# A change to a kernel

A Trainium2 kernel in raw Bass. Each change is traced through the code before it is run; then its result is given, and at the end why.

## The inputs

From the reference program:

~~~python
D_MODEL = 1024
BATCH = 1
SEQ = 256
DEPTH = 2
D_MIX = D_MODEL
D_RG = D_MIX // 2
RG_BLOCKS = 8
RG_BLOCK_W = D_RG // RG_BLOCKS
CONV_W = 4
RG_C = 8.0
GLA_HEADS = 4
GLA_VD = D_MIX - D_RG
GLA_KD = GLA_VD // 2
GLA_DK = GLA_KD // GLA_HEADS
GLA_DV = GLA_VD // GLA_HEADS
GLA_RANK = 16
GLA_TAU = 16.0
GLA_CHUNK = 64
D_IN = 2 * D_RG + 2 * GLA_KD + 2 * GLA_VD + GLA_RANK
D_FF = 2816
N_EXPERTS = 8
TOP_K = 2
N_DENSE = (DEPTH + 1) // 2
N_MOE = DEPTH // 2
EPS = 1e-6
CHUNK = 64
Q_BLOCK = 128
MLA_HEADS = 8
Q_LORA = 384
KV_LORA = 256
QK_NOPE = 64
QK_ROPE = 32
V_HEAD = 64
ROPE_THETA = 10000.0
MLSTM_HEADS = 8
MLSTM_HEAD_DIM = 64
MLSTM_W = MLSTM_HEADS * MLSTM_HEAD_DIM
MLSTM_CONV = 4
FFN_CONV = 3
MLA_W = MLA_HEADS * V_HEAD
IN_SIZES = (Q_LORA, KV_LORA, QK_ROPE,
            MLSTM_W, MLSTM_W, MLSTM_W, MLSTM_W,
            MLSTM_HEADS, MLSTM_HEADS,
            D_MODEL, D_MODEL)
IN_COLS = sum(IN_SIZES)
_drawn_inputs = setup_inputs
def setup_inputs(seed=0):
    out = dict(first_inputs(seed))
    for name, value in second_inputs(seed + 1).items():
        if name != "x":
            out[name + "_2"] = value
    return out
def setup_inputs(seed=0):
    import zlib
    import numpy as np
    out = dict(_drawn_inputs(seed))
    spreads = {}
    factors = {'rg_conv_b': 4.186,
     'rg_ba': 8.0,
     'rg_bx': 8.0,
     'gla_bg': 3.702,
     'gla_norm_g': 3.716,
     'norm_mix_w_2': 8.0,
     'q_norm_w_2': 8.0,
     'kv_norm_w_2': 8.0,
     'mlstm_conv_b_2': 64.0,
     'mlstm_head_norm_w_2': 8.0,
     'norm_ffn_w_2': 5.994,
     'ffn_conv_b_2': 6.382,
     'final_norm_w_2': 8.128}
    for name, (base, spread) in spreads.items():
        noise = np.random.default_rng([zlib.crc32(name.encode()), seed]).standard_normal(out[name].shape)
        drawn = base * np.exp(spread * noise) if base else spread * noise
        out[name] = __import__('jax').numpy.asarray(drawn.astype(out[name].dtype))
    for name, factor in factors.items():
        out[name] = (out[name] * factor).astype(out[name].dtype)
    return out
~~~

## The kernel

This version passes the check below. Parts that the changes do not touch are left out, as marked.

~~~python
from collections import Counter
from contextlib import ExitStack
import numpy as np
import concourse.bass as bass
from concourse import mybir
F32 = mybir.dt.float32
F32R = mybir.dt.float32r
I32 = mybir.dt.int32
U32 = mybir.dt.uint32
ALU = mybir.AluOpType
ACT = mybir.ActivationFunctionType
AX_X = mybir.AxisListType.X
P = 128
T = 256
TB = T // P
DM = 1024
KB = DM // P
EPS = 1e-6
DFF = 2816
EXPERTS = 8
# ... lines 21 to 27 stand in the diff
ADA_PER_LAYER = KB * ADA_SLOTS
ADA_AT = [1, 2, 1, 2] + [1] * 18
BIG_NEG = -1.0e30
ROPE_THETA = 10000.0
# ... lines 32 to 35 left out
GLA_CHUNK = 64
# ... lines 37 to 40 left out
PACK1 = dict(ada_b=0, norm_mix=48, norm_ffn=56, conv_w=64, conv_b=80, ba=84, bx=88, lam=92, bg=96,
             gla_g=98, final=99)
PACK1_ROWS = 107
PACK2 = dict(ada_b=0, norm_mix=48, norm_ffn=56, q_norm=64, kv_norm=67, conv_w=69, conv_b=101,
             head_norm=109, final=113)
PACK2_ROWS = 121
FFN_FB = DFF // P
# ... lines 48 to 52 left out
gm_sb h_ready hm_ready k_sb kend_psum kend_sb kr_sb kt_sb lf_abs lf_exp m_rows mb_psum mod_psum mult_sb
norm_mul norm_sq norm_std norm_sum o_psum outT_psum out_sb params q_sb qkm_sb qr_sb rgchain_v rgchain_m
ri_psum rope_ready scores_psum silu_done sp_exp states_sb stored u_ready units_used up_done v_sb
vcol_ready w_arg w_exp wout_psum x_psum x_ready ycat_ready yla_sb yml_ready z_br z_cq z_gate z_gm z_k
z_q z_qm z_rgx z_v zeroed headsq_sb headsum_psum outgate_sb scores_sb z_loggate z_outgate z_narrow
heads_psum headstd_sb split_hi split_lo h_lo rot_psum rot_sb down_hi down_lo moe_hi moe_lo moe_silu
# ... lines 59 to 62 left out
MOE_CHUNKS = -(-DFF // MOE_WIDE)
MOE_HI = 4
# ... lines 65 to 76 left out
N_UNITS = len(EXPERT_UNITS)
# ... lines 78 to 113 left out
def unit_plan():
    order = []
    for li in range(2):
# ... lines 117 to 123 left out
    for li in range(2):
# ... lines 125 to 133 left out
    for key in order:
        parts = {"kr": 4, "if": 2, "uqn": 3, "uqr": 12, "ukv": 4}.get(key[0], 1)
        count[pos % RING] += parts
# ... lines 137 to 139 left out
def two_blocks(nc, d, out):
# ... lines 141 to 143 left out
    with ctx:
# ... lines 145 to 165 left out
        mod = sb("mod", [P, MODS])
        scale_a = sb("scale_a", [P, 2, KB])
# ... lines 168 to 173 left out
        bank = [ctx.enter_context(nc.psum_tensor(f"bank{i}", [P, 512], F32)) for i in range(8)]
# ... lines 175 to 183 left out
        act_chain, dve_chain = sem("act_chain"), sem("dve_chain")
# ... lines 185 to 215 left out
        h_hi = rounded("h_hi", [P, KB, T], "arena", 4352)
        h_low = rounded("h_low", [P, KB, T], "h")
        w_hi = [rounded(f"w_hi{i}", [P, SLOT], "arena", c)[:, :] for i, c in enumerate((7424, 9472, 11520, 0))]
# ... lines 219 to 239 left out
        def ada_place(n):
            layer, m = divmod(n, ADA_PER_LAYER)
            return (layer, m % KB, m // KB) if layer == 0 else (layer, m // ADA_SLOTS, m % ADA_SLOTS)
        def param_loads():
            rows_in = region(0, 8 * P).rearrange("p (k f) -> p k f", k=8)
            first = [(c_rows[0:KB, :], d["c"][0].rearrange("(r f) -> r f", f=P)),
# ... lines 246 to 250 left out
            def pack(i, row, vec):
# ... lines 252 to 292 left out
        def _(sp):
# ... lines 294 to 297 left out
            for key in order:
# ... lines 299 to 303 left out
                if key[0] == "moe":
# ... lines 305 to 310 left out
                    if chunk_blocks(c) * P == MOE_WIDE:
                        cs = slice(c * MOE_WIDE, (c + 1) * MOE_WIDE)
# ... lines 313 to 319 left out
                elif kind in cols1:
                    c0 = cols1[kind] + 256 * j
                    load(key, slot_view(key, KB, 256), win1[li][:, :, c0:c0 + 256])
# ... lines 323 to 340 left out
                elif kind == "if":
                    dst = slot_view(key, KB, 16)
                    for n, c0 in enumerate((2720, 2728)):
                        load(key, dst[:, :, 8 * n:8 * n + 8], win2[li][:, :, c0:c0 + 8])
                elif kind in cols2:
                    c0 = cols2[kind] + 256 * j
                    load(key, slot_view(key, KB, 256), win2[li][:, :, c0:c0 + 256])
# ... lines 348 to 373 left out
        def _(pool):
            nc.gpsimd.memset(gate_w[:, :, :, :, :], 0.0).then_inc(s["zeroed"], 1)
            for n in range(4 * ADA_PER_LAYER):
                layer, kb, j = ada_place(n)
# ... lines 378 to 380 left out
                w = d["ada_w" if layer < 2 else "ada_w_2"][layer % 2]
# ... lines 382 to 384 left out
        def _(pe):
# ... lines 386 to 388 left out
            def need(name, n=1):
                got[name] += n
                pe.wait_ge(s[name], got[name])
            def fill(b, readers=1):
                if fills[b]:
                    pe.wait_ge(bank_free[b], fills[b])
                fills[b] += readers
            def mm(out, lhsT, rhs, start=True, stop=True, inc=None, shared=False):
                ins = nc.tensor.matmul(out, lhsT, rhs, start=start, stop=stop, skip_group_check=shared)
                if inc is not None:
                    ins.then_inc(s[inc], 1)
                elif owed:
                    ins.then_inc(s["units_used"], owed.pop())
                return ins
            def arrive(key):
                slot, count, _ = plan[key]
# ... lines 405 to 437 left out
                    mm(bank[1][:, 0:T], ones, sq[:, kb, :], start=(kb == 0), stop=(kb == KB - 1),
                       inc="norm_sum" if kb == KB - 1 else None)
            def modulation(b, j0=MOD_PARTS[0][0], j1=MOD_PARTS[0][1]):
# ... lines 441 to 451 stand in the diff
                nc.tensor.transpose(bank[6][:, 0:2 * KB], c_rows[0:2 * KB, :], ident[0:2 * KB, 0:2 * KB])\
                    .then_inc(s["c_psum"], 1)
                pe.wait_ge(s["params"], 16 * N_PARAMS)
# ... lines 455 to 472 left out
            def mixer1(li):
# ... lines 474 to 506 left out
                for hh, b in enumerate((7, 0)):
                    fill(b)
                    r = slice(64 * hh, 64 * hh + 64)
# ... lines 510 to 517 left out
                for n, b in enumerate((1, 2, 3)):
                    fill(b)
                    r = slice(64 * (n % 2), 64 * (n % 2) + 64)
# ... lines 521 to 530 left out
                for hh, b in enumerate((6, 7)):
                    fill(b)
                    r = slice(64 * hh, 64 * hh + 64)
                    for pair in range(2):
                        head = 2 * pair + hh
                        for tb in range(TB):
                            c0 = pair * T + tb * P
                            mm(bank[b][:, c0:c0 + P], vt[:, tb, head * P:(head + 1) * P],
                               sc[:, hh * 4 + pair * 2 + tb, :], start=(pair == 0 and tb == 0), stop=True,
                               shared=True)
                        for n in range(1, 4):
                            c0 = pair * T + n * GLA_CHUNK
                            mm(bank[b][:, c0:c0 + GLA_CHUNK], st[r, n - 1, pair, :],
                               qint[r, pair, n * GLA_CHUNK:(n + 1) * GLA_CHUNK], start=False, stop=True,
                               shared=True, inc="o_psum" if pair and n == 3 else None)
                if li == 0:
                    need("ada_done")
                fill(2)
                modulation(2, MOD_PARTS[1][0], MOD_PARTS[1][0] + KB)
                need("headsq_sb", 2)
# ... lines 551 to 557 stand in the diff
                project(key, b, KB, hk, 2, per_kb=per_kb, inc=inc)
            def project_out(kind, li, banks):
                need("ycat_ready")
                for j, b in enumerate(banks):
# ... lines 562 to 582 left out
            def mixer2(li):
# ... lines 584 to 601 left out
                for b5 in range(5):
                    c0 = 0 if b5 < 3 else T
                    mm(bank[0][:, c0:c0 + T], ones, csq[:, b5, :], start=b5 in (0, 3), stop=b5 in (2, 4),
# ... lines 605 to 674 left out
                def scores(head):
                    b = head % 2
                    fill(b)
                    r = slice(64 * (head % 2), 64 * (head % 2) + 64)
                    row = 64 * (head % 2) + 32 * (head % 4 // 2)
                    rr = slice(row, row + 32)
                    for qb in range(TB):
                        c0, keys = (0, P) if qb == 0 else (P, T)
                        mm(bank[b][:, c0:c0 + keys], qn[r, head // 2, qb * P:(qb + 1) * P],
                           kn[r, head // 2, 0:keys], start=(qb == 0), stop=False, shared=True)
                        mm(bank[b][:, c0:c0 + keys], qro[rr, head // 4, qb * P:(qb + 1) * P], kro[rr, 0:keys],
# ... lines 686 to 694 left out
                def values(head):
# ... lines 696 to 700 left out
                    r = slice(64 * (head % 2), 64 * (head % 2) + 64)
                    hv = slice(head * 64, head * 64 + 64)
# ... lines 703 to 713 left out
                    else:
                        project_half(("gml", li, 1), 6, step - 6, "z_gm")
                fill(5)
# ... lines 717 to 723 stand in the diff
                    if step >= 2:
                        values(step - 2)
                need("v_sb", 2)
# ... lines 727 to 730 left out
                def log_weights(head):
                    b = head % 2
                    fill(b)
                    for c0, t0 in ((0, 0), (T, P)):
                        mm(bank[b][:, c0:c0 + T - t0], sel[:, head * P:(head + 1) * P], grow("m")[:, t0:T],
                           inc="mb_psum" if t0 else None)
                def products(head):
                    b = 6 if head % 2 else 7
                    fill(b)
                    r = slice(64 * (head % 2), 64 * (head % 2) + 64)
                    mm(bank[b][:, 0:T], qk[r, 4 + head // 2, 0:P], qk[r, head // 2, :])
                    mm(bank[b][:, T:384], qk[r, 4 + head // 2, P:T], qk[r, head // 2, P:T], inc="scores_psum")
                def combine(head):
# ... lines 744 to 748 left out
                    r = slice(64 * (head % 2), 64 * (head % 2) + 64)
                    for c0, lhs in ((0, lambda tb: vt[:, tb, head * 64:head * 64 + 64]),
                                    (T, lambda tb: ones[:, 0:64])):
                        mm(bank[b][r, c0:c0 + T], lhs(0), sw[:, 0:T], start=(c0 == 0), stop=False, shared=True)
                        mm(bank[b][r, c0 + P:c0 + T], lhs(1), sw[:, T:384], start=False, stop=True, shared=True,
                           inc="heads_psum" if c0 else None)
# ... lines 755 to 792 left out
                branch("brmla", 1, yla, (5, 1))
                branch("brml", 0, yml, (6, 3))
                branch("brml", 1, yml, (4, 2))
                for j, b in enumerate((0, 5, 3, 7)):
# ... lines 797 to 816 stand in the diff
                    cols = slice(k * P, (k + 1) * P)
                    out = bank[4 + k // 2][:, (k % 2) * T:(k % 2 + 1) * T]
                    mm(out, w_hi2[:, cols], hidden_hi[:, n, :], start=(first and k % 2 == 0), stop=False, shared=True)
                    mm(out, low[:, fb2, cols], hidden_hi[:, n, :], start=False, stop=False, shared=True)
                    mm(out, w_hi2[:, cols], hidden_low[:, n, :], start=False, stop=last, shared=True,
                       inc="down_done" if k == KB - 1 else None)
            def ffn(kind, li, f0):
                for b in range(8):
                    fill(b, readers=b // 4)
                for f in range(FFN_FB + 1):
                    if f < FFN_FB:
                        c, fb2 = divmod(f, 2)
                        keys = [(kind + n, li, c) for n in "13"]
                        if fb2 == 0:
# ... lines 831 to 833 left out
                        up_split(c, [plan[k][0] for k in keys], fb2, 2 * (f % 2), first=(f == 0))
                        if fb2 == 1:
                            owed.append(2)
                    if f >= 1:
                        c, fb2 = divmod(f - 1, 2)
                        pe.wait_ge(s["down_lo"], f0 + f)
                        down_split(plan[(kind + "2", li, c)][0], fb2, (f - 1) % 2,
                                   (down_hi_ffn if kind == "w" else down_hi_conv)[(f - 1) % 2], f == 1, f == FFN_FB)
                        if fb2 == 1:
                            owed.append(1)
            def moe_route():
                for b in range(8):
                    fill(b, readers=0)
# ... lines 847 to 871 left out
                for b in range(8):
                    fill(b, readers=0)
# ... lines 874 to 884 left out
            def moe_gathered():
# ... lines 886 to 924 left out
                def up_unit(n, e, w, c, part):
# ... lines 926 to 930 left out
                    hi = moe_w_hi[n % MOE_HI].rearrange("p (k f) -> p k f", k=kbs)
# ... lines 932 to 935 left out
                    for i in range(kbs):
                        kb = part * kbs + i
                        mm(out[:, 0:width], hx_hi[e % 2][:, kb, :], hi[:, i, :], start=(kb == 0), stop=False)
                        mm(out[:, 0:width], hx_low[e % 2][:, kb, :], hi[:, i, :], start=False, stop=False)
# ... lines 940 to 944 left out
                def down_unit(n, e, c, part):
                    q = e * MOE_CHUNKS + c
                    slot = (MOE0 + n) % RING
                    hi = moe_w_hi[n % MOE_HI].rearrange("p (k f) -> p k f", k=2)
                    low = w_low[:, slot, :].rearrange("p (k f) -> p k f", k=2)
                    first, last = c == 0, c == MOE_CHUNKS - 1
                    if part == 0:
                        pe.wait_ge(s["moe_ht_lo"], q + 1)
                        if first and e >= 1:
                            pe.wait_ge(s["moe_y"], 2 * e)
                    pe.wait_ge(s["moe_hi"], n + 1)
                    for i in range(2):
                        cols = slice((2 * part + i) * P, (2 * part + i + 1) * P)
                        for half in range(2):
                            f = slice(half * 512, (half + 1) * 512)
                            mm(bank[4 + half][:, :], ht_hi[q % 2][:, cols], hi[:, i, f],
                               start=(first and part == 0 and i == 0), stop=False)
                            mm(bank[4 + half][:, :], ht_low[q % 2][:, cols], hi[:, i, f], start=False, stop=False)
                    pe.wait_ge(s["moe_lo"], n + 1)
                    for i in range(2):
                        cols = slice((2 * part + i) * P, (2 * part + i + 1) * P)
                        for half in range(2):
                            f = slice(half * 512, (half + 1) * 512)
                            mm(bank[4 + half][:, :], ht_hi[q % 2][:, cols], low[:, i, f], start=False,
# ... lines 969 to 991 left out
            def moe_dense():
                PAIR_BLOCKS = 2 * FFN_FB
                pe.sem_inc(s["dn_down"], 1)
                def unit(pair, i, u):
                    n = i * N_UNITS + u
                    slot, count, _ = plan[("moe", i, u)]
# ... lines 998 to 1015 left out
                def dense_down(pair, i, c, units, first, last):
                    for j in range(chunk_blocks(c)):
# ... lines 1018 to 1024 left out
                        for k in range(KB):
                            mm(bank[4 + k // 2][:, (k % 2) * T:(k % 2 + 1) * T], wv[:, j % 2, k * P:(k + 1) * P], g,
                               start=(first and c == 0 and j == 0 and k % 2 == 0), stop=last, shared=True,
# ... lines 1028 to 1032 left out
                def expert(pair, i, first=False, last=False):
                    dense_up(pair, i, 0, where[(False, 0)])
                    for c in range(1, MOE_CHUNKS):
                        dense_up(pair, i, c, where[(False, c)])
                        dense_down(pair, i, c - 1, where[(True, c - 1)], first, False)
# ... lines 1038 to 1042 left out
                for i in range(2):
                    expert(0, i, first=(i == 0))
# ... lines 1045 to 1053 left out
                    moe_dense()
            start()
            norm_sum()
# ... lines 1057 to 1062 stand in the diff
            mixer1(1)
            norm_sum()
            moe_route()
            moe()
            norm_sum()
            start_modulation()
# ... lines 1069 to 1079 stand in the diff
            for tb in range(TB):
                for g in range(2):
                    b = tb * 2 + g
                    fill(b)
# ... lines 1084 to 1088 left out
        def _(act):
            got = Counter()
            chain = Counter()
            def need(name, n=1):
                got[name] += n
                act.wait_ge(s[name], got[name])
            def settle(ins):
                chain["act"] += 1
                ins.then_inc(act_chain, 1)
                act.wait_ge(act_chain, chain["act"])
# ... lines 1099 to 1104 left out
            def func(out, in_, f, **kw):
                return nc.scalar.activation(out, in_, f, **kw)
# ... lines 1107 to 1117 left out
            def split_high(kind, li, chunk):
                if chunk < CHUNKS:
                    for w in range(2):
                        slot, count, _ = plan[(kind + "13"[w], li, chunk)]
                        act.wait_ge(slot_full[slot], 16 * count)
                        func(w_hi[(2 * chunk + w) % 4], ring[:, slot, :], ACT.Copy).then_inc(s["split_hi"], 1)
            def down_rows_high(kind, li, f, f0):
                slot, count, _ = plan[(kind + "2", li, f // 2)]
# ... lines 1126 to 1134 left out
            def norm(biases, ffn_kind=None, li=0):
                if biases == 24:
                    need("ycat_ready", KB if ffn_kind == "u" else 1)
                if ffn_kind:
                    split_high(ffn_kind, li, 0)
                for j in range(KB // 2):
                    need("x_ready", 2)
                    func(region(j * 2 * T, 2 * T), x[:, 2 * j:2 * j + 2, :].rearrange("p k t -> p (k t)"),
                         ACT.Square).then_inc(s["norm_sq"], 1)
                need("norm_sum")
                tell(func(region(2304, T), bank[1][:, 0:T], ACT.Sqrt, scale=1.0 / DM, bias=EPS), "norm_std", 1)
# ... lines 1146 to 1154 stand in the diff
                u = M1["u"].rearrange("p (b t) -> p b t", b=4)
                for g in range(2):
                    need("z_rgx")
                    for i in range(2):
                        b4 = 2 * g + i
                        ins = func(u[:, b4, :], bank[g][:, i * T:(i + 1) * T], ACT.Identity,
                                   scale=v[:, PACK1["conv_w"] + 12 + b4:PACK1["conv_w"] + 13 + b4],
                                   bias=v[:, PACK1["conv_b"] + b4:PACK1["conv_b"] + b4 + 1])
# ... lines 1163 to 1169 left out
                tell(func(M1["lf"], M1["lf"], ACT.Ln, bias=1.0), "lf_exp")
# ... lines 1171 to 1177 left out
                tell(func(small[:, 4:8], small[:, 4:8], ACT.Ln, bias=1.0), "sp_exp")
# ... lines 1179 to 1187 left out
                for g, (dst, bias) in enumerate(((rr, "ba"), (ii, "bx"))):
                    for half in range(2):
                        need("ri_psum")
                        b = 2 * g + half
                        for i in range(2):
                            b4 = 2 * half + i
                            ins = func(dst[:, b4, :], bank[b][:, i * T:(i + 1) * T], ACT.Sigmoid,
                                       bias=v[:, PACK1[bias] + b4:PACK1[bias] + b4 + 1])
# ... lines 1196 to 1220 left out
                for half in range(2):
                    need("headsum_psum")
                    tell(func(M1["ostd"][:, half * 512:(half + 1) * 512], bank[half][:, :], ACT.Sqrt,
                              scale=1.0 / P, bias=EPS), "headstd_sb", half)
            def mixer2(li):
# ... lines 1226 to 1232 left out
                tell(func(grow("lf"), grow("lf"), ACT.Ln, bias=1.0), "lf_exp")
# ... lines 1234 to 1236 left out
                settle(func(M2["rs"][:, 0:T], bank[0][:, 0:T], ACT.Sqrt, scale=1.0 / 384, bias=EPS))
                tell(func(M2["rs"][:, T:2 * T], bank[0][:, T:2 * T], ACT.Sqrt, scale=1.0 / 256, bias=EPS),
# ... lines 1239 to 1265 left out
                def exponentials(head):
# ... lines 1267 to 1269 left out
                    for qb in range(TB):
                        c0, n = (o, P) if qb == 0 else (o + P, T)
                        ins = func(M2["prob"][:, c0:c0 + n], M2["prob"][:, c0:c0 + n], ACT.Exp,
                                   bias=small[:, col + qb:col + qb + 1],
# ... lines 1274 to 1318 left out
            def conv_last_tap(v, qk, g, b):
                need("z_qm")
                for i in range(2):
                    b8 = 2 * g + i
                    ins = func(qk[:, b8, :], bank[b][:, i * T:(i + 1) * T], ACT.Identity,
                               scale=v[:, PACK2["conv_w"] + 24 + b8:PACK2["conv_w"] + 25 + b8],
                               bias=v[:, PACK2["conv_b"] + b8:PACK2["conv_b"] + b8 + 1])
                tell(ins, "conv_last")
            def ffn(f0):
                for f in range(FFN_FB):
                    down_rows_high("w", 0, f, f0)
                    act.wait_ge(s["up_done"], f0 + f + 1)
# ... lines 1331 to 1337 left out
            def moe_high(n):
                slot, count, _ = plan[("moe", n // N_UNITS, n % N_UNITS)]
# ... lines 1340 to 1415 left out
            def conv_ffn(li, f0):
                t1, t2 = vcol[:, 4 + 2 * li, :], vcol[:, 5 + 2 * li, :]
                s0 = f0 - F0["conv0"]
                def taps(f):
                    act.wait_ge(s["up_done"], f0 + f + 1)
                    if f >= 2:
                        act.wait_ge(s["g_ready"], f0 + f - 1)
                    for w in range(2):
                        blk = w * FFN_FB + f
                        ins = func(MF["cv"][:, (2 * (f % 2) + w) * T:(2 * (f % 2) + w + 1) * T],
                                   bank[2 * (f % 2) + w][:, 0:T], ACT.Identity,
                                   scale=t2[:, blk:blk + 1],
                                   bias=t2[:, 2 * FFN_FB + blk:2 * FFN_FB + blk + 1])
                    ins.then_inc(s["conv_a"], 1)
                def gelu(f):
                    act.wait_ge(s["conv_v"], s0 + f + 1)
                    c0 = 2 * (f % 2) * T
                    func(MF["cv"][:, c0:c0 + T], MF["cv"][:, c0:c0 + T], ACT.Gelu_apprx_tanh)\
# ... lines 1434 to 1462 left out
        def _(dve):
            got = Counter()
            chain = Counter()
            def need(name, n=1):
                got[name] += n
                dve.wait_ge(s[name], got[name])
            def settle(ins):
                chain["dve"] += 1
                ins.then_inc(dve_chain, 1)
                dve.wait_ge(dve_chain, chain["dve"])
# ... lines 1473 to 1478 left out
            def tt(out, a, b, op):
                return nc.vector.tensor_tensor(out, a, b, op)
# ... lines 1481 to 1484 left out
            def stt(out, a, sc, b, op0, op1):
                return nc.vector.scalar_tensor_tensor(out, a, sc, b, op0, op1)
            def ada_piece(n):
                layer, kb, j = ada_place(n)
                slot = n % ADA_SLOTS
                dve.wait_ge(ada_full[slot], 16 * (n // ADA_SLOTS + 1))
                scalar = c_col[:, layer // 2, kb:kb + 1]
                if kb == 0:
                    ins = ts(ada_acc[:, j, :], ada_in[:, slot, :], scalar, ALU.mult)
                else:
                    dve.wait_ge(s["ada_used"], n if layer == 0 else n - ADA_SLOTS + 1)
                    ins = stt(ada_acc[:, j, :], ada_in[:, slot, :], scalar, ada_acc[:, j, :], ALU.mult, ALU.add)
                ins.then_inc(s["ada_used"], 1)
            def ada_finish(layer):
                dve.wait_ge(s["ada_used"], (layer + 1) * ADA_PER_LAYER)
                dve.sem_inc(s["ada_done"], 1)
            late_pieces = iter(range(KB, ADA_PER_LAYER))
            def late(li, count):
# ... lines 1503 to 1517 stand in the diff
                        need("split_hi")
                        slot = plan[(kind + "13"[w], li, chunk)][0]
                        tt(w_low[:, slot, :], ring[:, slot, :],
                           w_hi[(2 * chunk + w) % 4].bitcast(F32), ALU.subtract).then_inc(s["split_lo"], 1)
            def split_down(kind, li, f, f0):
                dve.wait_ge(s["down_hi"], f0 + f + 1)
                slot = plan[(kind + "2", li, f // 2)][0]
                rows_of = slice((f % 2) * DM, (f % 2 + 1) * DM)
                hi = (down_hi_ffn if kind == "w" else down_hi_conv)[f % 2]
                tt(hidden_low[:, f % 2, :], hidden[:, f % 2, :], hidden_hi[:, f % 2, :].bitcast(F32), ALU.subtract)
                tt(w_low[:, slot, rows_of], ring[:, slot, rows_of], hi[:, :].bitcast(F32), ALU.subtract)\
                    .then_inc(s["down_lo"], 1)
# ... lines 1530 to 1537 stand in the diff
                for kb in range(KB):
                    stt(out[:, kb, :], x[:, kb, :], scale[:, kb:kb + 1], region(2048, T), ALU.mult, ALU.mult)\
                        .then_inc(s[inc], 1)
            def start():
# ... lines 1542 to 1558 left out
                settle(ts(turns, ang, float(1.0 / (2.0 * np.pi)), ALU.mult, ROUND_MAGIC, ALU.add))
                settle(ts(turns, turns, ROUND_MAGIC, ALU.subtract))
                settle(stt(ang, turns, -TWO_PI_HI, ang, ALU.mult, ALU.add))
                settle(stt(ang, turns, -TWO_PI_LO, ang, ALU.mult, ALU.add))
                settle(ts(cosa, ang, float(np.pi / 2), ALU.add))
                settle(ts(flag, cosa, float(np.pi), ALU.is_gt))
                settle(stt(cosa, flag, float(-2.0 * np.pi), cosa, ALU.mult, ALU.add))
# ... lines 1566 to 1571 left out
            def log_sigmoid(dst, ax, xb, e_name="lf_exp"):
                tell(stt(ax, xb, -1.0, xb, ALU.mult, ALU.max), "lf_abs")
                need(e_name)
                settle(stt(dst, xb, 0.0, ax, ALU.min, ALU.subtract))
            def mixer1(li):
# ... lines 1577 to 1581 left out
                for g in range(2):
                    need("conv1")
                    need("z_rgx")
                    for lag in (1, 2, 3):
                        for i in range(2):
                            b4 = 2 * g + i
                            ins = stt(u[:, b4, lag:T], bank[g][:, i * T:(i + 1) * T - lag],
                                      col("conv_w", (3 - lag) * 4 + b4), u[:, b4, lag:T], ALU.mult, ALU.add)
# ... lines 1590 to 1595 left out
                for b2 in range(2):
                    ins = ts(fx[:, b2 * T:(b2 + 1) * T], bank[4][:, b2 * T:(b2 + 1) * T], col("bg", b2), ALU.add)
# ... lines 1598 to 1600 left out
                for b2 in range(2):
                    ins = nc.vector.tensor_tensor_scan(M1["bb"][:, b2 * T:(b2 + 1) * T],
                                                       const[:, C_RESET:C_RESET + T],
                                                       M1["lf"][:, b2 * T:(b2 + 1) * T], 0.0, ALU.mult, ALU.add)
                settle(ins)
                lam = v[:, PACK1["lam"]:PACK1["lam"] + 4]
                tell(stt(small[:, 4:8], lam, -1.0, lam, ALU.mult, ALU.max), "c8_ready")
                bb = M1["bb"].rearrange("p (c t) -> p c t", t=GLA_CHUNK)
                view = lambda name: M1[name].rearrange("p (c t) -> p c t", t=GLA_CHUNK)
                tt(view("qloc"), bb, bb[:, :, GLA_CHUNK // 2 - 1:GLA_CHUNK // 2].to_broadcast([P, 8, GLA_CHUNK]),
                   ALU.subtract)
                tell(stt(view("kend"), bb, -1.0, bb[:, :, GLA_CHUNK - 1:].to_broadcast([P, 8, GLA_CHUNK]),
                         ALU.mult, ALU.add), "b_ready")
# ... lines 1614 to 1616 left out
                settle(tt(small[:, 0:4], small[:, 0:4], small[:, 4:8], ALU.add))
# ... lines 1618 to 1628 left out
                settle(ts(M1["rec"], M1["mu"], 1.0, ALU.add))
                settle(nc.vector.reciprocal(M1["rec"], M1["rec"]))
                settle(stt(M1["mu"], M1["mu"], 2.0, M1["rec"], ALU.mult, ALU.mult))
# ... lines 1632 to 1640 left out
                for n, b in enumerate((1, 2, 3)):
                    need("heads_psum")
                    for pair in range(2):
                        for hh in range(2):
                            r = slice(64 * hh, 64 * hh + 64)
# ... lines 1646 to 1648 left out
                            else:
                                ins = stt(st[r, n, pair, :], st[r, n - 1, pair, :],
                                          small[r, 16 + pair * 4 + n:17 + pair * 4 + n], upd, ALU.mult, ALU.add)
# ... lines 1652 to 1661 left out
                for b4 in range(4):
                    sl = slice(b4 * T, (b4 + 1) * T)
                    ins = nc.vector.tensor_tensor_scan(M1["mu"][:, sl], M1["aa"][:, sl], M1["u"][:, sl], 0.0,
                                                       ALU.mult, ALU.add)
# ... lines 1666 to 1670 left out
                for hh in range(2):
                    need("headstd_sb")
                    sl = slice(hh * 512, (hh + 1) * 512)
                    settle(nc.vector.reciprocal(M1["ostd"][:, sl], M1["ostd"][:, sl]))
                    tell(stt(M1["on"][:, sl], bank[6 + hh][:, :], col("gla_g", 0), M1["ostd"][:, sl],
                             ALU.mult, ALU.mult), None, 6 + hh)
                    for pair in range(2):
                        head = 2 * pair + hh
# ... lines 1679 to 1685 stand in the diff
            def residual(banks, gate_col, name):
                for j, b in enumerate(banks):
                    if name:
                        need(name)
                    for i in range(2):
                        k = 2 * j + i
                        ins = stt(x[:, k, :], bank[b][:, i * T:(i + 1) * T], mod[:, gate_col + k:gate_col + k + 1],
                                  x[:, k, :], ALU.mult, ALU.add)
# ... lines 1694 to 1696 left out
            def mixer2(li):
# ... lines 1698 to 1703 left out
                settle(ts(grow("fb"), bank[4][0:8, T:2 * T], gate_b[:, li, 1:2], ALU.add))
                log_sigmoid(grow("lf"), grow("lf"), grow("fb"))
                one8 = const[0:8, C_ONES:C_ONES + T]
                settle(nc.vector.tensor_tensor_scan(grow("b"), one8, grow("lf"), 0.0, ALU.mult, ALU.add))
                tell(stt(grow("a"), bank[4][0:8, 0:T], gate_b[:, li, 0:1], grow("b"), ALU.add, ALU.subtract), None, 4)
                settle(nc.vector.tensor_tensor_scan(grow("m"), one8, grow("a"), 0.0, ALU.mult, ALU.max))
                tell(tt(grow("mm"), grow("b"), grow("m"), ALU.add), "m_rows")
# ... lines 1711 to 1714 left out
                for b5 in range(5):
                    src = M2["cq"][:, b5 * T:(b5 + 1) * T] if b5 < 3 else M2["ckv"][:, (b5 - 3) * T:(b5 - 2) * T]
                    w = col("q_norm", b5) if b5 < 3 else col("kv_norm", b5 - 3)
                    ins = stt(src, src, w, M2["rs"][:, 0:T] if b5 < 3 else M2["rs"][:, T:2 * T],
# ... lines 1719 to 1727 left out
                tell(tt(M2["kro"], M2["kro"], M2["kr"], ALU.add), "rot_sb")
# ... lines 1729 to 1732 left out
                for g in range(2):
                    sl = slice(g * T, (g + 1) * T)
# ... lines 1735 to 1737 left out
                tell(tt(M2["qro"], M2["qro"], M2["qr"], ALU.add), "rot_sb")
                need("atok_psum")
                tell(nc.vector.tensor_copy(small[:, 112:128], bank[5][:, 0:16]), None, 5)
                def masked(head):
# ... lines 1742 to 1745 left out
                    tell(stt(M2["prob"][:, o:o + 384], bank[b][:, 0:384], QK_SCALE,
                             const[:, C_CHUNKMASK:C_CHUNKMASK + 384], ALU.mult, ALU.add), None, b)
                    for qb in range(TB):
                        c0, n = (o, P) if qb == 0 else (o + P, T)
                        ins = nc.vector.tensor_reduce(small[:, c + 4 + qb:c + 5 + qb], M2["prob"][:, c0:c0 + n],
# ... lines 1751 to 1775 left out
                modulation(2 + li, 1, 5)
                def log_weights(head):
# ... lines 1778 to 1780 left out
                    ts(wm[:, 0:T], bank[b][:, 0:T], small[:, 112 + head:113 + head], ALU.subtract, 0.0, ALU.max)
                    tell(ts(wm[:, T:384], bank[b][:, T:384], small[:, 120 + head:121 + head], ALU.subtract,
                            0.0, ALU.max), "w_arg", b)
                def weights(head):
# ... lines 1785 to 1790 left out
                    tell(stt(sw, bank[b][:, 0:384], 0.125, wm, ALU.mult, ALU.mult), "scores_sb", b)
                def outputs(pair):
# ... lines 1793 to 1795 left out
                    settle(stt(den, bank[b][:, T:2 * T], -1.0, M2["emb"][:, pair * T:(pair + 1) * T],
# ... lines 1797 to 1910 left out
            def moe_gathered():
# ... lines 1912 to 1922 left out
                def gathered(e):
                    for half in range(2):
                        dve.wait_ge(s["moe_hx_hi"], 2 * e + half + 1)
                        high = hx_hi[e % 2][:, 4 * half:4 * half + 4, :].rearrange("p k q -> p (k q)")
                        ins = tt(hx_low[e % 2][:, 4 * half:4 * half + 4, :].rearrange("p k q -> p (k q)"),
                                 bank[6 + half][:, :], high.bitcast(F32), ALU.subtract)
                    ins.then_inc(s["moe_gather_in"], 1)
                def low(n):
                    slot = (MOE0 + n) % RING
                    dve.wait_ge(s["moe_hi"], n + 1)
                    tt(w_low[:, slot, :], ring[:, slot, :], moe_w_hi[n % MOE_HI].bitcast(F32), ALU.subtract)\
                        .then_inc(s["moe_lo"], 1)
                def low_turned(q):
                    width = chunk_blocks(q % MOE_CHUNKS) * P
                    dve.wait_ge(s["moe_ht_hi"], q + 1)
                    tt(ht_low[q % 2][:, 0:width], bank[2 * (q % 2)][:, 0:width],
                       ht_hi[q % 2][:, 0:width].bitcast(F32), ALU.subtract).then_inc(s["moe_ht_lo"], 1)
                def add(e, pairs):
                    for j in pairs:
                        dve.wait_ge(s["moe_spread"], 4 * e + j + 1)
                        for k in (2 * j, 2 * j + 1):
                            ins = stt(x[:, k, :], bank[6 + j % 2][:, (k % 2) * T:(k % 2 + 1) * T],
                                      mod[:, 40 + k:41 + k], x[:, k, :], ALU.mult, ALU.add)
# ... lines 1946 to 1954 left out
                for e in range(EXPERTS):
                    for i, (w, c, part) in enumerate(EXPERT_UNITS):
# ... lines 1957 to 1978 left out
                        if c == 0 and w == "w3" and e >= 1:
                            add(e - 1, (0, 1) if part == 0 else (2, 3))
# ... lines 1981 to 1984 left out
                add(EXPERTS - 1, range(4))
                ada_finish(2)
            def moe_dense():
# ... lines 1988 to 2012 left out
                for k in range(KB):
                    ins = stt(x[:, k, :], bank[4 + k // 2][:, (k % 2) * T:(k % 2 + 1) * T], mod[:, 40 + k:41 + k],
                              x[:, k, :], ALU.mult, ALU.add)
                    ins.then_inc(s["x_ready"], 1)
            def conv_ffn(li, f0, ada_layer):
                t1, t2 = vcol[:, 4 + 2 * li, :], vcol[:, 5 + 2 * li, :]
                c0 = f0 - F0["conv0"]
                pieces = iter(range(0) if ada_layer is None else
                              range(ada_layer * ADA_PER_LAYER, (ada_layer + 1) * ADA_PER_LAYER))
                def taps(f):
                    dve.wait_ge(s["conv_a"], c0 + f + 1)
                    for lag in (1, 2):
                        for w in range(2):
                            i = 2 * (f % 2) + w
                            blk = (2 - lag) * 2 * FFN_FB + w * FFN_FB + f
                            ins = stt(MF["cv"][:, i * T + lag:(i + 1) * T], bank[i][:, 0:T - lag],
                                      t1[:, blk:blk + 1], MF["cv"][:, i * T + lag:(i + 1) * T],
                                      ALU.mult, ALU.add)
# ... lines 2031 to 2033 left out
                for f in range(FFN_FB):
# ... lines 2035 to 2037 left out
                    dve.wait_ge(s["gelu_done"], c0 + f + 1)
# ... lines 2039 to 2049 left out
                residual((4, 5, 6, 7), 40, None)
            start()
            modulation(0, 0, 0)
            norm(scale_a[:, 0, :], h, "norm_mul")
# ... lines 2054 to 2059 stand in the diff
            mixer1(1)
            norm(scale_a[:, 1, :], h, "norm_mul")
            moe_route()
            moe()
            norm(vcol[:, 1, PACK1["final"]:PACK1["final"] + KB], x, "x_ready")
            modulation(2, 0, 0)
            norm(scale_a[:, 0, :], h, "norm_mul")
# ... lines 2067 to 2078 stand in the diff
                need("outT_psum")
                tell(nc.vector.tensor_copy(region(2560 + b * 512, 512), bank[b][:, :]), "out_sb", b)
def kernel(**inputs):
# ... lines 2082 to 2093 left out
~~~

## The check

Each version is built for the chip and then run in the instruction-level simulator with its race detector on. The run must end, and the outputs must be finite and agree with the reference within bounds. A version can fail by a data race, a semaphore race, a deadlock, NaN or inf, wrong values, a read of memory that it has not written, or a refusal by the build. The simulator fills memory that was never written with NaN and refuses most reads of bytes that still belong to an earlier tile.

## Change 1, to the kernel above

~~~diff
--- before.py
+++ after.py
@@ -21,7 +21,7 @@
 CHUNK_COLS = 256
 CHUNKS = DFF // CHUNK_COLS
 MODS = 6 * KB
-MOD_PARTS = ((0, 2 * KB), (2 * KB, MODS))
+MOD_PARTS = ((0, 2 * KB), (2 * KB, 5 * KB), (5 * KB, MODS))
 RING = 6
 SLOT = 2048
 ADA_SLOTS = 3
@@ -441,11 +441,14 @@
                 for j in range(j0, j1):
                     piece, c = divmod(j * P, SLOT)
                     mm(bank[b][:, j:j + 1], ada_acc[:, piece, c:c + P], ones[:, 0:1],
-                       inc="mod_psum" if j + 1 in (MOD_PARTS[0][1], MOD_PARTS[1][1]) else None)
+                       inc="mod_psum" if j + 1 in [end for _, end in MOD_PARTS] else None)
             def start_modulation():
                 need("ada_done")
                 fill(0)
                 modulation(0)
+            def gate_modulation():
+                fill(7)
+                modulation(7, *MOD_PARTS[2])
             def start():
                 pe.wait_ge(s["first_in"], 16 * len(FIRST_LOADS))
                 fill(6)
@@ -551,7 +554,7 @@
                 for half in range(2):
                     fill(half)
                     mm(bank[half][:, :], ones, M1["osq"][:, half * 512:(half + 1) * 512], inc="headsum_psum")
-                modulation(2, MOD_PARTS[1][0] + KB, MODS)
+                modulation(2, MOD_PARTS[1][0] + KB, MODS if li else MOD_PARTS[1][1])
                 project_out("wout", li, (2, 3, 5, 4))
             def project_bank(key, b, inc, per_kb=None, readers=1):
                 fill(b, readers)
@@ -717,7 +720,7 @@
                 for step in range(9):
                     if step < 8:
                         scores(step)
-                        modulation(5, MOD_PARTS[1][0] + 4 * step, MOD_PARTS[1][0] + 4 * step + 4)
+                        modulation(5, MOD_PARTS[1][0] + 3 * step, MOD_PARTS[1][0] + 3 * step + 3)
                         beside_attention(step)
                     if step >= 1:
                         weighted(step - 1)
@@ -797,20 +800,28 @@
                     fill(b)
                     project(("wout2", li, j), b, KB, hk, 2, per_kb=None if j else "ycat_ready", inc="wout_psum")
             def up_split(chunk, slots, fb2, b, first=False):
-                for w in range(2):
-                    hi = w_hi[(2 * chunk + w) % 4].rearrange("p (k f) -> p k f", k=KB)
+                cols = slice(fb2 * P, (fb2 + 1) * P)
+                his = [w_hi[(2 * chunk + w) % 4].rearrange("p (k f) -> p k f", k=KB) for w in range(2)]
+                def high(w):
                     low = w_low[:, slots[w], :].rearrange("p (k f) -> p k f", k=KB)
-                    cols = slice(fb2 * P, (fb2 + 1) * P)
                     for kb in range(KB):
                         if first and w == 0:
                             need("h_ready")
-                        mm(bank[b + w][:, 0:T], hi[:, kb, cols], h_hi[:, kb, :], start=(kb == 0), stop=False)
+                        mm(bank[b + w][:, 0:T], his[w][:, kb, cols], h_hi[:, kb, :], start=(kb == 0), stop=False)
                         mm(bank[b + w][:, 0:T], low[:, kb, cols], h_hi[:, kb, :], start=False, stop=False)
-                    if first and w == 0:
-                        need("h_lo")
+                def rest(w):
                     for kb in range(KB):
-                        mm(bank[b + w][:, 0:T], hi[:, kb, cols], h_low[:, kb, :], start=False, stop=(kb == KB - 1),
-                           inc="up_done" if w and kb == KB - 1 else None)
+                        if first and w == 0:
+                            need("h_lo")
+                        mm(bank[b + w][:, 0:T], his[w][:, kb, cols], h_low[:, kb, :], start=False,
+                           stop=(kb == KB - 1), inc="up_done" if w and kb == KB - 1 else None)
+                high(0)
+                if not first:
+                    rest(0)
+                high(1)
+                if first:
+                    rest(0)
+                rest(1)
             def down_split(slot, fb2, n, w_hi2, first, last):
                 low = w_low[:, slot, :].rearrange("p (k f) -> p k f", k=2)
                 for k in range(KB):
@@ -1057,6 +1068,7 @@
             start_modulation()
             mixer1(0)
             norm_sum()
+            gate_modulation()
             ffn("w", 0, 0)
             start_modulation()
             norm_sum()
@@ -1069,11 +1081,13 @@
             norm_sum()
             mixer2(0)
             norm_sum()
+            gate_modulation()
             ffn("u", 0, F0["conv0"])
             start_modulation()
             norm_sum()
             mixer2(1)
             norm_sum()
+            gate_modulation()
             ffn("u", 1, F0["conv1"])
             norm_sum()
             pe.wait_ge(s["x_ready"], 11 * KB)
@@ -1146,9 +1160,7 @@
                 if biases is not None:
                     for kb in range(KB):
                         need("norm_mul")
-                        if ffn_kind:
-                            func(h_hi[:, kb, :], h[:, kb, :], ACT.Identity, bias=mod[:, biases + kb:biases + kb + 1])
-                        func(h[:, kb, :], h[:, kb, :], ACT.Identity,
+                        func(h_hi[:, kb, :] if ffn_kind else h[:, kb, :], h[:, kb, :], ACT.Identity,
                              bias=mod[:, biases + kb:biases + kb + 1]).then_inc(s["h_ready"], 1)
             def mixer1(li):
                 v = vcol[:, li, :]
@@ -1503,15 +1515,16 @@
                 if li == 0:
                     for _ in range(count):
                         ada_piece(next(late_pieces))
-            def modulation(layer, part, b):
-                need("mod_psum")
+            def modulation(layer, part, b, parts=1):
+                need("mod_psum", parts)
                 pack = (PACK1, PACK2)[layer // 2]
-                g = pack[("norm_mix", "norm_ffn")[part]]
                 v = vcol[:, layer, :]
-                c0, c1 = MOD_PARTS[part]
+                c0, c1 = MOD_PARTS[part][0], MOD_PARTS[part + parts - 1][1]
                 tell(tt(mod[:, c0:c1], bank[b][:, c0:c1], v[:, c0:c1], ALU.add), None, b)
-                settle(stt(scale_a[:, part, :], mod[:, 24 * part + 8:24 * part + 16], 1.0, v[:, g:g + 8],
-                           ALU.add, ALU.mult))
+                if part < 2:
+                    g = pack[("norm_mix", "norm_ffn")[part]]
+                    settle(stt(scale_a[:, part, :], mod[:, 24 * part + 8:24 * part + 16], 1.0, v[:, g:g + 8],
+                               ALU.add, ALU.mult))
             def split_low(kind, li, chunk):
                 if chunk < CHUNKS:
                     for w in range(2):
@@ -1530,8 +1543,8 @@
             def split_h(norms):
                 for kb in range(KB):
                     dve.wait_ge(s["h_ready"], norms * KB + kb + 1)
-                    ins = tt(h_low[:, kb, :], h[:, kb, :], h_hi[:, kb, :].bitcast(F32), ALU.subtract)
-                ins.then_inc(s["h_lo"], 1)
+                    stt(h_low[:, kb, :], h[:, kb, :], mod[:, 24 + kb:25 + kb], h_hi[:, kb, :].bitcast(F32),
+                        ALU.add, ALU.subtract).then_inc(s["h_lo"], 1)
             def norm(scale, out, inc):
                 need("norm_std")
                 settle(nc.vector.reciprocal(region(2048, T), region(2304, T)))
@@ -1679,7 +1692,7 @@
                         ins = tt(h[:, 4 + head, :], M1["on"][:, (2 * hh + pair) * T:(2 * hh + pair + 1) * T],
                                  M1["silug"][:, head * T:(head + 1) * T], ALU.mult)
                 tell(ins, "ycat_ready")
-                modulation(li, 1, 2)
+                modulation(li, 1, 2, parts=1 + li)
                 if li == 0:
                     split_low("w", 0, 0)
                 residual((2, 3, 5, 4), 16, "wout_psum")
@@ -2054,6 +2067,7 @@
             mixer1(0)
             norm(scale_a[:, 1, :], h, "norm_mul")
             split_h(1)
+            modulation(0, 2, 7)
             ffn(0, 1)
             modulation(1, 0, 0)
             norm(scale_a[:, 0, :], h, "norm_mul")
@@ -2067,12 +2081,14 @@
             mixer2(0)
             norm(scale_a[:, 1, :], h, "norm_mul")
             split_h(5)
+            modulation(2, 2, 7)
             conv_ffn(0, F0["conv0"], 3)
             modulation(3, 0, 0)
             norm(scale_a[:, 0, :], h, "norm_mul")
             mixer2(1)
             norm(scale_a[:, 1, :], h, "norm_mul")
             split_h(7)
+            modulation(3, 2, 7)
             conv_ffn(1, F0["conv1"], None)
             norm(vcol[:, 3, PACK2["final"]:PACK2["final"] + KB], x, "x_ready")
             for b in range(4):
~~~

### Trace

1. Hunks in order.
   - `MOD_PARTS` becomes (0,16), (16,40), (40,48).
   - PE `modulation` signals `mod_psum` at ends 16, 40 and 48. `gate_modulation` is new on bank 7.
   - `mixer1` on PE ends at column 48 for li=1 and at 40 for li=0.
   - The `mixer2` attention loop takes 3 columns per step in bank 5.
   - `up_split` has a new order and `h_lo` waits per kb.
   - Three PE calls of `gate_modulation` follow `norm_sum`.
   - ACT `norm` writes only `h_hi` when `ffn_kind` is set.
   - DVE `modulation` takes `parts` and skips `scale_a` for part 2.
   - `split_h` adds the bias itself and increments `h_lo` 8 times.
   - Three DVE calls `modulation(…, 2, 7)` follow `split_h`.

2. Column coverage.
   - Every layer starts with `start_modulation`, columns 0..15, with an increment at j+1=16.
   - `mixer1(0)`: 16..23 gives no increment, since 24 is not an end. 24..39 increments at 40.
   - `mixer1(1)`: 16..23, then 24..47, with increments at 40 and 48.
   - `mixer2`: step 0 covers 16..18, step 4 covers 28..30, step 7 covers 37..39 with an increment at 40.
   - `gate_modulation` covers 40..47 and increments at 48.
   - No column is missed in any layer.

3. `mod_psum` counts on DVE.
   - Layer 0 takes 1, then 1 with `parts=1`, then 1 for part 2.
   - Layer 1 takes 1, then `need("mod_psum", 2)`, with c0=16 and c1=`MOD_PARTS[2][1]`=48.
   - Layers 2 and 3 take 1, 1, 1.
   - Each layer totals 3 on both sides. PE is the only incrementer, and the Trainium skill's TensorE page says matmuls complete in program order, so the last count covers all earlier columns.

4. Does the late gate product read an `ada_acc` that DVE has begun to overwrite? Columns 40..47 lie in piece 2, elements 1024..2047.
   - The layer 1 pieces fit `ADA_AT`, whose sum is 6+18=24=`ADA_PER_LAYER`. The body of DVE `ffn` is hidden, but it is called after `modulation(0, 2, 7)`, whose `need("mod_psum")` waits for that product.
   - `conv_ffn(0, F0["conv0"], 3)` forms its layer 3 pieces after `modulation(2, 2, 7)`.
   - `late` only touches layer 0. It is complete before `need("ada_done")` in PE `mixer1`.
   - Layer 1 finishes its reads in `mixer1(1)`, ahead of `moe`. The printed lines keep every read ahead of the next overwrite.

5. Bank 7 accounting. `fill(7)` in `gate_modulation` waits for the earlier readers and adds one.
   - In `mixer1` the last printed reader is `tell(..., None, 6 + hh)`. In `mixer2` it is the residual of the output projection on banks (0, 5, 3, 7).
   - The new DVE `tell(tt(mod...), None, b)` with b=7 supplies the one owed release.
   - `ffn` then runs `fill(b, readers=b // 4)`, which waits for that release before down products enter bank 7.
   - DVE reads and PE writes of bank 7 are therefore ordered.

6. Could that `fill` deadlock? PE stands at `fill(7)` until DVE has passed `split_h` and the gate.
   - `split_h` waits for `h_ready`. ACT gives that from `norm_mul`. DVE gives `norm_mul` after `norm_std`, which needs `norm_sum`.
   - PE issued `norm_sum` and the gate matmuls before `ffn`.
   - ACT's `split_high(..., 0)` waits on `slot_full` for chunk 0, not on any matmul of this FFN. The DVE chunk 0 split for "w" is issued before the residual.
   - Nothing in the visible chain waits for PE's FFN.

7. `split_h` data. `h_low` is allocated as `rounded("h_low", [P, KB, T], "h")`, so it overlays `h`.
   - kb=0: DVE writes normalised h[0] and increments `norm_mul`. ACT reads h[0], writes `h_hi[0]`, and increments `h_ready`.
   - DVE waits for `norms * KB + kb + 1`: 9 for norms=1 and kb=0, 13 for kb=4, 16 for kb=7. It then computes (h+mod[24+kb])-h_hi and writes over h.
   - ACT's read is complete by that wait. DVE's earlier write of h is ordered through ACT's `norm_mul` wait, which covers the same-engine read-after-write.
   - The overlay is element for element, as in the subtraction it replaces. The bias equals ACT's `mod[:, biases + kb]` with biases=24. Value preserved.

8. Does a consumer still need biased `h`? `up_split` reads only `h_hi` and `h_low`. The MoE norm is called in hidden lines. An `ffn_kind` makes `split_high` look up `kind + "1"` chunks in `plan`, while MoE units are keyed "moe", so the MoE norm fits the unchanged branch that writes h.

9. Operand rules: `stt` takes two SBUF tensors and a [P,1] fp32 scalar, all starting at partition 0. That is legal on VectorE. The part 2 `tt` has one PSUM input and one SBUF input.

10. `h_lo` counts: DVE adds 8 per FFN.
    - PE's `rest(0)` with `first` calls `need("h_lo")` for kb 0..7, raising the target by 8 per FFN. Targets after the three FFNs are 8, 16 and 24.
    - The printed code shows no other waiter. Hidden lines are not guessed at.
    - Each wait stands before the matmul that reads that kb. `rest(1)` comes after all eight.

11. `up_split` order. First block: high(0) in bank 0, high(1) in bank 1, rest(0), rest(1). Two groups are open at once in different banks, and the first_mm clear covers only its own bank.
    - Later blocks run high(0), rest(0), high(1), rest(1), the old order.
    - `up_done` is attached to the last matmul of w=1, after both banks are complete.
    - The weights for w=1 had no wait inside the old function either, so their wait stands before the call, in lines partly hidden. Moving high(1) earlier stays behind it.
    - `owed` increments land on a later matmul, and extra matmuls do not lose any.

12. `mod` hazards: the gate write touches columns 40..47, while ACT may read 0..7 or 24..31. Disjoint.
    - The previous readers of 40..47 are DVE residual or MoE additions, with norms and settled instructions in between.
    - The new value is read by `residual((4, 5, 6, 7), 40, None)` after a whole FFN. PE's `fill(7)` wait on its release and the later down products tie it in.
    - `scale_a[:, 1, :]` needs columns 32..39, which lie inside part 1 (16..39).

13. Forecast: no fault found. The riskiest new access is the in-place `h_low` write over `h` that ACT reads, closed by `dve.wait_ge(s["h_ready"], norms * KB + kb + 1)`. Next is the delayed `ada_acc` read, closed by `need("mod_psum", parts)` before the FFN. The remaining risk is a hidden user of `h_lo`, of `MOD_PARTS` or of biased `h`.

Verdict before the run: it passes the check (chance of passing: 91 in 100).

### Result

The version passed the check. It also gave the right result on a Trainium2 chip.

## Why change 1 passed

A near version failed with a data race:

~~~text
PsumBankConflict: PSUM bank conflict (core 0): DVE READ(bank2) and the earlier PE WRITE(bank2) both use PSUM bank 2, partitions 0-31, and nothing orders them: the earlier instruction is PE instruction #2229 and engine DVE is only synchronized with PE instructions through #2221.
Prior Instruction I-3775 :  PE Matmult out=[dt.float32@bank2_set+47:[[512, 128], [1, 1]]] in=[dt.float32@const_set:[[1985, 128], [1, 1]], dt.float32@ada_acc_set+6016:[[6144, 128], [1, 128]]] start_tensor_calc=True stop_tensor_calc=True tile_size=(128, 128) tile_position=(0, 0)  update:S[mod_psum]++1
[cut]
~~~

From that version to this one:

~~~diff
--- before.py
+++ after.py
@@ -549,5 +549,5 @@
                 if li == 0:
                     need("ada_done")
-                fill(2, readers=1 + li)
+                fill(2)
                 modulation(2, MOD_PARTS[1][0], MOD_PARTS[1][0] + KB)
                 need("headsq_sb", 2)
@@ -1516,9 +1516,9 @@
                     for _ in range(count):
                         ada_piece(next(late_pieces))
-            def modulation(layer, part, b):
-                need("mod_psum")
+            def modulation(layer, part, b, parts=1):
+                need("mod_psum", parts)
                 pack = (PACK1, PACK2)[layer // 2]
                 v = vcol[:, layer, :]
-                c0, c1 = MOD_PARTS[part]
+                c0, c1 = MOD_PARTS[part][0], MOD_PARTS[part + parts - 1][1]
                 tell(tt(mod[:, c0:c1], bank[b][:, c0:c1], v[:, c0:c1], ALU.add), None, b)
                 if part < 2:
@@ -1693,7 +1693,5 @@
                                  M1["silug"][:, head * T:(head + 1) * T], ALU.mult)
                 tell(ins, "ycat_ready")
-                modulation(li, 1, 2)
-                if li == 1:
-                    modulation(1, 2, 2)
+                modulation(li, 1, 2, parts=1 + li)
                 if li == 0:
                     split_low("w", 0, 0)
~~~

In layer 1 the tail of `mixer1` writes bank 2 in two calls under one `fill(2)`: columns 16..23, then 24..47, with `mod_psum` increments at columns 39 and 47. DVE must not read the bank between them. `modulation(li, 1, 2, parts=1 + li)` runs `need("mod_psum", parts)` with 2, so the `tt` over columns 16..47 starts only after column 47 has completed.

The near version called `modulation(li, 1, 2)` and then `modulation(1, 2, 2)`, each waiting for one increment. Its first call could read columns 16..39 once column 39 had signalled, with the next 8 matmuls, columns 40..47, still to come. The message fits. The PE write is to `bank2_set+47` with `update:S[mod_psum]++1`, instruction #2229, and DVE was synchronized only through #2221, 8 earlier, which is likely column 39.

The columns are disjoint, but that does not help. The Trainium skill's PSUM page says a TensorE write and a VectorE read in one bank and quadrant collide even at disjoint columns, and the message names partitions 0-31 of bank 2.

The merged read makes one `tell`, so `fill(2)` with one reader balances it, where the near version had `readers=1 + li` for two. A chip run of the near version: not run.

The trace in hindsight. The forecast was right. Step 3 holds the deciding line: `need("mod_psum", 2)` with one read of columns 16 to 48 (exclusive), and a total of 3 per layer on both sides. It treated this as a count and a question of finished columns, and did not ask whether DVE could read bank 2 while PE wrote other columns of it. Step 13 therefore ranked the `h_low` overlay and the `ada_acc` read as the riskiest and left this place out. Steps 4, 6, 8, 10 and 11 rest partly on left-out lines, and 13 says that a hidden user of `h_lo`, of `MOD_PARTS` or of biased `h` remained open. The pass gives no sign of a fault there, for this run only.

To carry over. When a change splits a PSUM result into parts with a signal each, check that no reader woken by an early part touches a bank that the matmuls of a later part still write, even at disjoint columns, and that the number of releases still matches `fill`.
